# A change to a kernel

A Trainium2 kernel in raw Bass. Each change is traced through the code before it is run; then its result is given, and at the end why.

## The inputs

From the reference program:

~~~python
D_MODEL = 1024
BATCH = 1
SEQ = 2048
DEPTH = 2
CHUNK = 64
HEAD_DIM = 64
RMS_EPS = 1e-6
ATTN_SCALE = HEAD_DIM ** -0.5
A_HEADS = 4
A_V_DIM = 2 * HEAD_DIM
A_QK = A_HEADS * 2 * HEAD_DIM
A_WIDTH = A_HEADS * A_V_DIM
A_Q_BLOCK = 128
B_HEADS = 8
B_KV_HEADS = 2
B_GROUP = B_HEADS // B_KV_HEADS
B_WIDTH = B_HEADS * HEAD_DIM
B_KV = B_KV_HEADS * HEAD_DIM
WINDOW = 128
WINDOW_CHUNKS = WINDOW // CHUNK
T5_BUCKETS = 32
T5_MAX_DIST = 128
C_HEADS = 16
C_WIDTH = C_HEADS * HEAD_DIM
C_LEFT_CHUNKS = 8
C_BAND = (C_LEFT_CHUNKS + 1) * CHUNK
C_REL_CLIP = 128
EVEN_SIZES = (A_QK, A_QK, A_WIDTH, A_WIDTH, B_WIDTH, B_KV, B_KV, B_WIDTH)
EVEN_IN = 2 * A_QK + 2 * A_WIDTH + 2 * B_WIDTH + 2 * B_KV
EVEN_OUT = A_WIDTH + B_WIDTH
ODD_IN = 4 * C_WIDTH
N_EVEN = (DEPTH + 1) // 2
N_ODD = DEPTH // 2
kernel_name = 'chunk_causal_hybrid_diffattn_swa_chunkattn'
_drawn_inputs = setup_inputs
def setup_inputs(seed: int = 0) -> dict:
    key = jax.random.key(seed)
    ks = jax.random.split(key, 12)
    def nrm(k, shape, scale):
        return jax.random.normal(k, shape, jnp.float32) * scale
    return {
        'x': nrm(ks[0], (BATCH, SEQ, D_MODEL), 1.0),
        'norm_g': 1.0 + nrm(ks[1], (DEPTH, D_MODEL), 0.02),
        'final_g': 1.0 + nrm(ks[2], (D_MODEL,), 0.02),
        't5_table': nrm(ks[3], (T5_BUCKETS, A_HEADS + B_HEADS), 0.2),
        'w_in_even': nrm(ks[4], (N_EVEN, D_MODEL, EVEN_IN), D_MODEL ** -0.5),
        'w_out_even': nrm(ks[5], (N_EVEN, EVEN_OUT, D_MODEL), EVEN_OUT ** -0.5),
        'lam_params': nrm(ks[6], (N_EVEN, 4, HEAD_DIM), 0.1),
        'subln_g': 1.0 + nrm(ks[7], (N_EVEN, A_V_DIM), 0.02),
        'sinks': nrm(ks[8], (N_EVEN, B_HEADS), 0.5),
        'w_in_odd': nrm(ks[9], (N_ODD, D_MODEL, ODD_IN), D_MODEL ** -0.5),
        'w_out_odd': nrm(ks[10], (N_ODD, C_WIDTH, D_MODEL), C_WIDTH ** -0.5),
        'c_rel_bias': nrm(ks[11], (N_ODD, C_HEADS, 2 * C_REL_CLIP + 1), 0.2),
    }
def setup_inputs(seed=0):
    import zlib
    import numpy as np
    out = dict(_drawn_inputs(seed))
    spreads = {}
    factors = {'norm_g': 4.019, 'final_g': 7.758, 'subln_g': 8.0, 'sinks': 64.0, 'c_rel_bias': 7.612}
    for name, (base, spread) in spreads.items():
        noise = np.random.default_rng([zlib.crc32(name.encode()), seed]).standard_normal(out[name].shape)
        drawn = base * np.exp(spread * noise) if base else spread * noise
        out[name] = jnp.asarray(drawn.astype(out[name].dtype))
    for name, factor in factors.items():
        out[name] = (out[name] * factor).astype(out[name].dtype)
    return out
~~~

## The kernel

This version passes the check below. Parts that the changes do not touch are left out, as marked.

~~~python
from contextlib import ExitStack
import concourse.bass as bass
from concourse import mybir
F32 = mybir.dt.float32
F32R = mybir.dt.float32r
ALU = mybir.AluOpType
ACT = mybir.ActivationFunctionType
AX = mybir.AxisListType
P = 128
SEQ, D = 2048, 1024
KC = D // P
TILES = SEQ // P
BLK = 512
NBLK = SEQ // BLK
TPB = BLK // P
HD = 64
# ... lines 17 to 25 left out
REL = 383
ROW = 384
SLAB = 256
# ... lines 29 to 51 left out
class Stage:
    def __init__(self, nc, ctx, name, before=None):
        self.nc, self.ctx, self.name, self.before = nc, ctx, name, before
# ... lines 55 to 58 left out
    def sb(self, name, shape, dt=F32):
        return self.ctx.enter_context(self.nc.sbuf_tensor(f"{self.name}_{name}", shape, dt))
    def ps(self, name, shape):
        return self.ctx.enter_context(self.nc.psum_tensor(f"{self.name}_{name}", shape, F32))
# ... lines 63 to 67 left out
def project(nc, before, name, keep, x_dram, g_dram, w_dram, w_loaded, blocks, slabs, scr, held, ahead, src=None, ready=None):
    with ExitStack() as ctx:
        st = Stage(nc, ctx, name, before)
        norm = g_dram is not None
        HK, HT = KC // 2, BLK
        PASSES = SEQ // (2 * HT)
        A11, S2, S1, A12, S3, A22, S4 = range(7)
        own = 14 - len(held)
        own_sb = st.sb("operands", [P, own, HK * HT], F32R)
        places = [place.rearrange("p (c t) -> p c t", c=HK) for place in held + [own_sb[:, i, :] for i in range(own)]]
        a_hi, a_lo = places[0:7], places[7:14]
        w_hi = st.sb("w_hi", [P, 7, HK, P], F32R)
        w_lo = st.sb("w_lo", [P, 7, HK, P], F32R)
        raws = [st.sb("w_raw0", [P, KC * SLAB]) if ready is None else ready.w, st.sb("w_raw1", [P, KC * SLAB])]
        raw = [r[:, :].rearrange("p (c n) -> p c n", c=KC) for r in raws]
        t2 = st.sb("t2", [P, HK, P])
        f_all = st.sb("f", [P, 4, HK * P])
        hi_out = st.sb("hi_out", [P, 2, HT], F32R)
        lo_out = st.sb("lo_out", [P, 2, HT], F32R)
        full_out = st.sb("full_out", [P, 2, HT])
        first_sum, near_sum, far_sum = (st.sb(x, [P, HT]) for x in ("first_sum", "near_sum", "far_sum"))
        XS = 4
        x_sb = st.sb("x", [P, XS if ready is None else 2, D])
        x_buf = [x_sb[:, i, :] for i in range(XS)] if ready is None else [ready.x[:, 0, :], ready.x[:, 1, :], x_sb[:, 0, :], x_sb[:, 1, :]]
# ... lines 92 to 99 stand in the diff
            st.sem(x) for x in ("sq_done", "mean_done", "root_done", "inv_done", "xn_done", "xn_stored"))
        x_turned, cast, split, dve_sums, pool_sums = (st.sem(x) for x in ("x_turned", "cast", "split", "dve_sums", "pool_sums"))
        lent_loaded = st.sem("lent_loaded")
        half_loaded = {o: st.sem(f"half_loaded{o}") for o in ("a11", "a12", "a21", "a22")}
        w_cast, w_made, w_lent = st.sem("w_cast"), st.sem("w_made"), st.sem("w_lent")
        mm_done, copied, taken, act_done, dve_done, v_turned = (
            st.sem(x) for x in ("mm_done", "copied", "taken", "act_done", "dve_done", "v_turned"))
        stored_a, stored_b = st.sems("stored_a", 2), st.sems("stored_b", 2)
        if norm:
            tables, at = x_sb[:, 0:2, :].rearrange("p a b -> p (a b)"), 0
            lam_sb, prod = tables[:, 0:4 * HD].rearrange("p (a d) -> p a d", a=4), tables[:, 4 * HD:6 * HD].rearrange("p (a d) -> p a d", a=2)
            at = 6 * HD
# ... lines 112 to 124 left out
        N = len(slabs)
        G = PASSES * N
        PAIRS = TPB
        PREP = TILES // PASSES if norm else 0
        QUADS = ((0, 0), (1, 1), (1, 0), (0, 1))
        def tile_of(b):
            q, side = divmod(b, 2)
            p, q = divmod(q, PAIRS)
            return p * 2 * TPB + q + (0 if side else TPB)
# ... lines 134 to 139 stand in the diff
        def tile_at(b):
            if b in LENT:
                return raws[1][:, (b - LENT[0]) * D:(b - LENT[0] + 1) * D]
            return x_buf[slot_of(b)]
        arrivals = [[b for b in range(2 * PAIRS) if b not in LENT and slot_of(b) == i] + [("prep", j) for j in range(PREP) if j % XS == i]
                    + [2 * PAIRS + i] for i in range(XS)]
        def arrived(eng, b):
# ... lines 147 to 151 left out
        def halves_of(q):
            b = 2 * q if q < 3 * PAIRS // 2 else 2 * (q - 2)
            second, first = tile_at(b), tile_at(b + 1)
            a22 = g_sb[:, q % 2 * HK * P:(q % 2 + 1) * HK * P] if q >= 3 * PAIRS // 2 else second[:, HK * P:D]
            return first[:, 0:HK * P], first[:, HK * P:D], second[:, 0:HK * P], a22
        def operand_of(q, o):
            a11, a12, a21, a22 = halves_of(q)
            return {A11: a11, S2: f_all[:, 2 * (q % 2) + 1, :], S1: f_all[:, 2 * (q % 2), :], A12: a12, S3: a21, A22: a22, S4: a12}[o]
        STEPS = [(0, o) for o in range(6)] + [(1, A11), (0, S4)] + [(1, o) for o in range(1, 7)]
        def turn_at(q, o):
            if q < PAIRS:
# ... lines 163 to 179 stand in the diff
            return slice(q, q + TPB + 1, TPB)
        def block_of(n):
            e, quad = divmod(n, 4)
            p, s = divmod(e, N)
            rows, cols = QUADS[quad]
            return blocks[2 * slabs[s] + cols], p * 2 * HT + rows * HT
        kinds = [block_of(n)[0][0] for n in range(4 * G)]
        seconds = [sum(k != "v" for k in kinds[:n]) for n in range(4 * G + 1)]
        vs = [n for n in range(4 * G) if kinds[n] == "v"]
        v_index = {n: i for i, n in enumerate(vs)}
        V = len(vs) // PASSES
# ... lines 191 to 197 left out
        def quarters(e):
            r = raw[e % 2]
            return r[:, 0:HK, 0:P], r[:, 0:HK, P:SLAB], r[:, HK:KC, 0:P], r[:, HK:KC, P:SLAB]
# ... lines 201 to 205 left out
        def _(pool):
            st.clear_before(pool)
            def load_weights(e):
                first = slabs[e % N] * SLAB
                pool.dma_start(raw[e % 2], w_v[:, :, first:first + SLAB]).then_inc(w_loaded[e % 2], 16)
            def low(e, k):
                pool.wait_ge(w_cast, 7 * e + k + 1)
                nc.gpsimd.tensor_tensor(w_lo[:, k, :, :], w_source(e, k), w_hi[:, k, :, :].bitcast(F32), ALU.subtract).then_inc(w_made, 1)
            def first_weights(e):
# ... lines 215 to 218 left out
                nc.gpsimd.tensor_tensor(b11, b12, b11, ALU.subtract).then_inc(w_made, 1)
                pool.wait_ge(w_made, made_before(e) + 2)
                nc.gpsimd.tensor_tensor(t2[:, :, :], b22, b11, ALU.subtract).then_inc(w_made, 1)
# ... lines 222 to 224 left out
            def third_weights(e):
                b11, b12, b21, b22 = quarters(e)
                low(e, 3)
                nc.gpsimd.tensor_tensor(b12, b22, b12, ALU.subtract).then_inc(w_made, 1)
                low(e, 4)
            def last_weights(e):
                b11, b12, b21, b22 = quarters(e)
                pool.wait_ge(w_made, made_before(e) + 6)
                nc.gpsimd.tensor_tensor(b21, b21, t2[:, :, :], ALU.subtract).then_inc(w_made, 1)
# ... lines 234 to 238 left out
            def sums_of(q):
                a11, a12, a21, a22 = halves_of(q)
                if norm:
                    pool.wait_ge(xn_done, 2 * q + 1)
                    if q >= 2:
                        pool.wait_ge(x_turned, 7 * (q - 1))
                    nc.gpsimd.tensor_tensor(operand_of(q, S1), a21, a22, ALU.add).then_inc(pool_sums, 1)
                    pool.wait_ge(xn_done, 2 * q + 2)
                    pool.wait_ge(pool_sums, PS * q + 1)
                else:
                    pool.wait_ge(dve_sums, q + 1)
                    arrived(pool, 2 * q + 1)
                    if q >= 2:
                        pool.wait_ge(x_turned, 7 * (q - 1))
                nc.gpsimd.tensor_tensor(operand_of(q, S2), operand_of(q, S1), a11, ALU.subtract).then_inc(pool_sums, 1)
                nc.gpsimd.tensor_tensor(a21, a11, a21, ALU.subtract).then_inc(pool_sums, 1)
                pool.wait_ge(x_turned, turn_at(q, A12) + 1)
                pool.wait_ge(pool_sums, PS * q + PS - 2)
                nc.gpsimd.tensor_tensor(a12, a12, operand_of(q, S2), ALU.subtract).then_inc(pool_sums, 1)
            if norm:
                nc.gpsimd.memset(keep["ident"][:, :], 0.0).then_inc(ident_set, 1)
# ... lines 260 to 264 left out
            for q in range(PAIRS):
                sums_of(q)
                if q == LENT[0] // 2:
                    pool.wait_ge(x_turned, 7 * (q + 1))
# ... lines 269 to 275 left out
            def weight_sums(e):
# ... lines 277 to 279 left out
                nc.gpsimd.tensor_tensor(b11, b12, b11, ALU.subtract).then_inc(w_made, 1)
                pool.wait_ge(w_made, made_before(e) + 1)
                nc.gpsimd.tensor_tensor(t2[:, :, :], b22, b11, ALU.subtract).then_inc(w_made, 1)
                nc.gpsimd.tensor_tensor(b12, b22, b12, ALU.subtract).then_inc(w_made, 1)
                pool.wait_ge(w_lent, 4)
                pool.wait_ge(w_made, made_before(e) + 2)
                nc.gpsimd.tensor_tensor(b21, b21, t2[:, :, :], ALU.subtract).then_inc(w_made, 1)
# ... lines 287 to 295 left out
        def _(sp):
            def load_tile(b):
                if b in (6, 7):
                    sp.wait_ge(x_turned, 7)
                if b >= 2 * PAIRS:
                    sp.wait_ge(x_turned, 7 * PAIRS)
# ... lines 302 to 305 left out
            def load_halves(place, o):
                for q in (PAIRS + 2, PAIRS + 3):
# ... lines 308 to 312 left out
                    else:
                        sp.wait_ge(x_turned, turn_at(q - 2, o) + 1)
                        sp.wait_ge(dve_sums, DS + 6)
                    sp.dma_start(half, xn_v[tile_of(2 * q + (place in ("a11", "a12")))][:, at:at + HK * P]).then_inc(half_loaded[place], 16)
            def load_prep(i):
                sp.wait_ge(x_turned, 7 * PAIRS)
# ... lines 319 to 326 left out
            def load_tables():
                sp.wait_ge(x_turned, 7 * PAIRS * PASSES)
# ... lines 329 to 334 left out
                sp.dma_start(keep["sink"][:, :], src["sinks"].partition_broadcast(P)[:, 0]).then_inc(tables_loaded, 16)
# ... lines 336 to 339 left out
            def spread_row(r):
# ... lines 341 to 343 left out
                rows = bass.AP(tensor=one.tensor, offset=one.offset, ap=[[REL, heads], [0, P], [1, REL]])
                sp.dma_start(scr[("skew_a", "skew_b", "skew_c")[r]][:, :, 0:REL], rows).then_inc(rows_spread, 16)
            def store(n):
                (kind, factor, dest, at), first = block_of(n)
                buf, halves = n % 2, (stored_a[n % 2], stored_b[n % 2])
                if kind == "qk":
                    sp.wait_ge(act_done, n + 1)
                    sp.dma_start(qh[at:at + P, first:first + HT], hi_out[:, buf, :].bitcast(F32)).then_inc(stored_a[buf], 16)
                    sp.wait_ge(dve_done, seconds[n + 1])
                    sp.dma_start(ql[at:at + P, first:first + HT], lo_out[:, buf, :].bitcast(F32)).then_inc(stored_b[buf], 16)
                elif kind == "gate":
                    sp.wait_ge(dve_done, seconds[n + 1])
                    for part, sem in enumerate(halves):
                        lo = part * HT // 2
                        sp.dma_start(gt[at:at + P, first + lo:first + lo + HT // 2], hi_out[:, buf, lo:lo + HT // 2].bitcast(F32)).then_inc(sem, 16)
                else:
                    sp.wait_ge(act_done, n + 1)
                    values = hi_out[:, buf, :].bitcast(F32).rearrange("p (t c) -> p t c", c=P)
                    for part, sem in enumerate(halves):
# ... lines 363 to 366 left out
                        else:
                            sp.dma_start(scr[dest][at // HD + part][:, first // P:first // P + TPB, :],
                                         values[:, :, part * HD:(part + 1) * HD]).then_inc(sem, 16)
# ... lines 370 to 374 left out
            for e in range(G):
# ... lines 376 to 381 left out
                if p == 0 and s == N - 3:
                    for b in range(2 * PAIRS, 2 * PAIRS + XS):
                        load_tile(b)
                    load_halves("a22", A22)
                for n in range(4 * e, 4 * e + 4):
                    if e == LAST and n % 4 in (0, 1, 3):
                        load_halves(*{0: ("a11", A11), 1: ("a21", S3), 3: ("a12", S4)}[n % 4])
# ... lines 389 to 406 left out
        def _(act):
# ... lines 408 to 411 left out
            early_junk = full_out[:, :, :].rearrange("p a b -> p (a b)")
            late_junk = f_all[:, 2:4, :].rearrange("p a n -> p (a n)")
            def square_first(q):
                square(2 * q, tile_of(2 * q), early_junk)
            def square_second(q):
                square(2 * q + 1, tile_of(2 * q + 1), hi_out[:, :, :].bitcast(F32).rearrange("p a b -> p (a b)"))
            def root_pair(q):
                act.wait_ge(mean_done, q + 1)
                nc.scalar.activation(root[:, pair_cols(q)], mean[:, pair_cols(q)], ACT.Sqrt).then_inc(root_done, 1)
# ... lines 421 to 428 stand in the diff
            def high_late(o):
                high(PAIRS + 2, o)
                high(PAIRS + 3, o)
            def cast_weights(e, k):
                if e >= G:
                    return
                act.wait_ge(w_loaded[e % 2], 16 * (e // 2 + 1))
# ... lines 436 to 438 left out
                    act.wait_ge(mm_done, 7 * (e - 1) + k + 1)
                nc.scalar.activation(w_hi[:, k, :, :], w_source(e, k), ACT.Copy).then_inc(w_cast, 1)
            def leave(n):
                (kind, factor, dest, at), first = block_of(n)
                buf = n % 2
                if n >= 2:
                    act.wait_ge(stored_a[buf], 16 * (n // 2))
# ... lines 446 to 452 stand in the diff
                    nc.scalar.activation(hi_out[:, buf, :], full_out[:, buf, :], ACT.Copy, scale=factor).then_inc(act_done, 1)
                else:
                    nc.scalar.activation(lo_out[:, buf, :].bitcast(F32), full_out[:, buf, :], ACT.Sigmoid).then_inc(act_done, 1)
            if norm:
                square_first(0)
                square_second(0)
                root_pair(0)
# ... lines 460 to 462 left out
            for q in range(PAIRS):
                high(q, HEAD[0])
                high(q, HEAD[1])
                high(q, HEAD[2])
                high(q, HEAD[3])
                if norm and q + 2 < PAIRS:
                    square_first(q + 2)
                high(q, HEAD[4])
                if norm and q + 2 < PAIRS:
                    square_second(q + 2)
                high(q, HEAD[5])
                high(q, HEAD[6])
# ... lines 475 to 482 left out
            for e in range(G):
                p, s = divmod(e, N)
                last, following = e == LAST, e == NEXT
                turns = [kinds[4 * e + i] == "v" for i in range(4)]
                act.wait_ge(mm_done, 7 * e + 1)
                if e >= 1:
                    act.wait_ge(taken, 6 * (e - 1) + 3)
                nc.scalar.activation(first_sum[:, :], acc[4 * e % 6][:, :], ACT.Copy).then_inc(copied, 1)
# ... lines 491 to 494 left out
                if last:
                    high_early(A11)
                cast_weights(e + 1, 0)
                if following:
                    high_late(S1)
# ... lines 500 to 532 left out
                if following:
                    high_late(S4)
# ... lines 535 to 540 left out
                if last:
                    high_early(S4)
# ... lines 543 to 546 left out
                if last:
                    high_late(S2)
                if p == 0 and norm and 1 <= s <= PREP:
                    t = 2 * TPB + s - 1
                    if s == 1:
                        act.wait_ge(x_turned, 7 * PAIRS)
# ... lines 553 to 557 left out
        def _(dve):
# ... lines 559 to 571 left out
                dve.wait_ge(sq_done, 2 * q + 2)
                mean_of(pair_cols(q))
            def invert_pair(q):
                dve.wait_ge(root_done, q + 1)
                invert(pair_cols(q))
            def scale_one(b):
                if b == 0:
# ... lines 579 to 586 stand in the diff
            def low_late(o):
                low(PAIRS + 2, o)
                low(PAIRS + 3, o)
            def first_sum_of(q):
                a11, a12, a21, a22 = halves_of(q)
                arrived(dve, 2 * q)
                if q >= 2:
                    dve.wait_ge(x_turned, turn_at(q - 2, S1) + 1)
                    dve.wait_ge(pool_sums, 3 * (q - 2) + 1)
                nc.vector.tensor_tensor(operand_of(q, S1), a21, a22, ALU.add).then_inc(dve_sums, 1)
            def early_first_sums():
                dve.wait_ge(x_turned, 7 * PAIRS)
                if norm:
                    dve.wait_ge(sq_done, 2 * PAIRS + PREP)
                for side in range(2):
                    q = PAIRS + side
# ... lines 603 to 605 left out
                    nc.vector.tensor_tensor(operand_of(q, S1), a21, a22, ALU.add).then_inc(dve_sums, 1)
            def early_second_sums():
                for side in range(2):
                    q = PAIRS + side
                    a11, a12, a21, a22 = halves_of(q)
                    dve.wait_ge(dve_sums, DS + 1 + side)
                    nc.vector.tensor_tensor(operand_of(q, S2), operand_of(q, S1), a11, ALU.subtract).then_inc(dve_sums, 1)
            def early_third_sums():
                for side in range(2):
                    a11, a12, a21, a22 = halves_of(PAIRS + side)
                    nc.vector.tensor_tensor(a21, a11, a21, ALU.subtract).then_inc(dve_sums, 1)
            def early_fourth_sums():
                for side in range(2):
                    q = PAIRS + side
                    a11, a12, a21, a22 = halves_of(q)
                    dve.wait_ge(x_turned, turn_at(q, A12) + 1)
                    dve.wait_ge(dve_sums, DS + 3 + side)
                    nc.vector.tensor_tensor(a12, a12, operand_of(q, S2), ALU.subtract).then_inc(dve_sums, 1)
            def late_sums():
                for side in range(2):
                    q = PAIRS + 2 + side
# ... lines 627 to 629 left out
                    dve.wait_ge(x_turned, turn_at(q - 2, S1) + 1)
                    dve.wait_ge(dve_sums, DS + 3 + side)
                    nc.vector.tensor_tensor(operand_of(q, S1), a21, a22, ALU.add).then_inc(dve_sums, 1)
                for side in range(2):
# ... lines 634 to 636 left out
                    dve.wait_ge(x_turned, turn_at(q - 2, S2) + 1)
                    dve.wait_ge(dve_sums, DS + 9 + side)
                    nc.vector.tensor_tensor(operand_of(q, S2), operand_of(q, S1), a11, ALU.subtract).then_inc(dve_sums, 1)
            def late_third_sums():
                for side in range(2):
                    a11, a12, a21, a22 = halves_of(PAIRS + 2 + side)
                    nc.vector.tensor_tensor(a21, a11, a21, ALU.subtract).then_inc(dve_sums, 1)
            def late_fourth_sums():
                for side in range(2):
                    q = PAIRS + 2 + side
                    a11, a12, a21, a22 = halves_of(q)
                    dve.wait_ge(x_turned, turn_at(q, A12) + 1)
                    dve.wait_ge(dve_sums, DS + 11 + side)
                    nc.vector.tensor_tensor(a12, a12, operand_of(q, S2), ALU.subtract).then_inc(dve_sums, 1)
            def low_weights(k):
                dve.wait_ge(w_cast, 7 + k + 1)
                nc.vector.tensor_tensor(w_lo[:, k, :, :], w_source(1, k), w_hi[:, k, :, :].bitcast(F32), ALU.subtract).then_inc(w_lent, 1)
# ... lines 654 to 668 left out
            def fill_last():
# ... lines 670 to 672 left out
                nc.vector.tensor_scalar(row_a, row_a, tab_a[:, far:far + 1], -1.0, ALU.subtract, ALU.mult).then_inc(rows_set, 1)
                nc.vector.tensor_scalar(row_b, row_b, -1.0, None, ALU.mult).then_inc(rows_set, 1)
                nc.vector.tensor_scalar(row_c, row_c, tab_c[:, 0:1], -1.0, ALU.subtract, ALU.mult).then_inc(rows_set, 1)
# ... lines 676 to 680 left out
            def room(n):
                if n < 2:
                    return
                if kinds[n - 2] == "v":
                    dve.wait_ge(v_turned, v_index[n - 2] + 1)
                else:
                    dve.wait_ge(dve_done, seconds[n - 1])
            def second(n):
                (kind, factor, dest, at), first = block_of(n)
                buf = n % 2
                if kind == "v":
                    return
                dve.wait_ge(act_done, n + 1)
                if kind == "qk":
                    nc.vector.scalar_tensor_tensor(out=lo_out[:, buf, :], in0=full_out[:, buf, :], scalar=factor, in1=hi_out[:, buf, :].bitcast(F32),
                                                   op0=ALU.mult, op1=ALU.subtract).then_inc(dve_done, 1)
                else:
                    nc.vector.tensor_tensor(hi_out[:, buf, :].bitcast(F32), full_out[:, buf, :], lo_out[:, buf, :].bitcast(F32), ALU.mult).then_inc(dve_done, 1)
# ... lines 699 to 724 left out
            for e in range(G):
# ... lines 726 to 739 left out
                if e >= 1:
                    dve.wait_ge(taken, 6 * e)
                nc.vector.tensor_tensor(near_sum[:, :], y[:, :], first_sum[:, :], ALU.add).then_inc(taken, 1)
# ... lines 743 to 756 left out
                nc.vector.tensor_copy(full_out[:, n % 2, :], x[:, :]).then_inc(taken, 1)
# ... lines 758 to 770 left out
                nc.vector.tensor_tensor(far_sum[:, :], y[:, :], first_sum[:, :], ALU.add).then_inc(taken, 1)
                room(n + 1)
                dve.wait_ge(taken, 6 * e + 3)
                nc.vector.tensor_tensor(full_out[:, (n + 1) % 2, :], z[:, :], far_sum[:, :], ALU.add).then_inc(taken, 1)
# ... lines 775 to 780 left out
                if e == LAST - 1:
                    early_third_sums()
                if last:
                    low_early(A22)
                    low_late(A11)
                if following:
                    low_late(S4)
                dve.wait_ge(mm_done, 7 * e + 6)
                room(n + 2)
                nc.vector.tensor_tensor(full_out[:, n % 2, :], w[:, :], far_sum[:, :], ALU.add).then_inc(taken, 1)
# ... lines 791 to 797 left out
                nc.vector.tensor_tensor(full_out[:, (n + 1) % 2, :], z[:, :], near_sum[:, :], ALU.add).then_inc(taken, 1)
                if last:
                    low_early(S4)
# ... lines 801 to 803 left out
                if last:
                    low_late(S2)
                    late_third_sums()
                if p == 0 and norm and 2 <= s <= PREP + 1:
                    t = 2 * TPB + s - 2
                    dve.wait_ge(root_done, PAIRS + s - 1)
                    invert(slice(t, t + 1))
# ... lines 811 to 815 left out
                    fill_row(row_a, tab_a, A_HEADS, 1)
                if norm and p == 1 and s in (3, 4):
                    fill_row(row_b, tab_b, B_HEADS, s - 3)
                if norm and p == 1 and s == 5:
                    fill_last()
        @block.tensor
        def _(pe):
            def turn(q, o):
# ... lines 824 to 832 stand in the diff
                    pe.wait_ge(xn_done, 2 * q + 2)
                else:
                    arrived(pe, 2 * q)
                    arrived(pe, 2 * q + 1)
                for o in HEAD:
                    if o == S1 and not norm:
                        pe.wait_ge(dve_sums, q + 1)
                    elif o in (S1, S2, S3, S4):
                        pe.wait_ge(pool_sums, PS * q + PS - {S1: 3, S2: 2, S3: 1, S4: 0}[o])
                    turn(q, o)
            def turn_early(o):
                if o == A11:
                    if vs:
                        pe.wait_ge(act_done, vs[V - 1] + 1)
                    for b in range(2 * PAIRS, 2 * PAIRS + XS):
                        arrived(pe, b)
                if o == S2:
                    pe.wait_ge(taken, 6 * LAST)
                if o in (S1, A12, S3, A22):
                    pe.wait_ge(split, turn_at(PAIRS + 1, {S1: A11, A12: S2, S3: S1, A22: A12}[o]) + 1)
                if o == S4:
                    pe.wait_ge(taken, 6 * LAST + 3)
                if o in (S1, S2, S3, S4):
                    pe.wait_ge(dve_sums, DS + {S1: 2, S2: 4, S3: 6, S4: 8}[o])
# ... lines 857 to 864 stand in the diff
                    pe.wait_ge(dve_sums, DS + 8 + {S1: 2, S2: 4, S3: 6, S4: 8}[o])
                turn(PAIRS + 2, o)
                turn(PAIRS + 3, o)
# ... lines 868 to 879 stand in the diff
                if s == 0:
                    pe.wait_ge(split, turn_at((p + 1) * PAIRS - 1, k) + 1)
                if e == NEXT and k in (2, 5):
                    pe.wait_ge(split, turn_at(PAIRS + 1, S4) + 1)
                if e == 1:
                    pe.wait_ge(w_lent, k + 1)
                else:
# ... lines 887 to 892 stand in the diff
                    pe.wait_ge(taken, 6 * (e - 1) + 2)
                if k == 3:
                    pe.wait_ge(copied, e + 1)
                if k == 4:
                    pe.wait_ge(taken, 6 * e + 1)
                if k == 5 and e >= 1:
                    pe.wait_ge(taken, 6 * (e - 1) + 3)
                if k == 6:
                    pe.wait_ge(taken, 6 * e + 4)
                bank = acc[(4 * e + (0, 1, 2, 0, 1, 3, 2)[k]) % 6]
                starts, stops = k in (0, 1, 2, 5), k in (3, 4, 5, 6)
                step = 0
                for c in range(HK):
                    if e == NEXT and c == 2 and k < 6:
                        turn_late(k + 1)
                    for wt, at in ((w_hi, a_hi), (w_hi, a_lo), (w_lo, a_hi)):
                        last = nc.tensor.matmul(bank[:, :], wt[:, k, c, :], at[k][:, c, :], start=starts and step == 0, stop=step == 3 * HK - 1, skip_group_check=True)
# ... lines 910 to 915 left out
            for e in range(G):
# ... lines 917 to 919 left out
                if e == LAST:
                    turn_early(A11)
                for k in range(1, 5):
                    product(e, k)
                    if e == LAST:
# ... lines 925 to 928 left out
                if e == LAST:
                    turn_early(A22)
                    turn_late(A11)
# ... lines 932 to 934 left out
                if e == LAST:
                    turn_early(S4)
# ... lines 937 to 939 left out
class FirstAhead:
# ... lines 941 to 945 left out
    def load(self, eng, part, row, rows, slots):
        cols = slice(0, BLK)
        source = self.scr[part][row:row + 2 * HD, cols].rearrange("(m p) t -> p m t", p=HD)
        eng.dma_start(self.low[rows, slots, cols].bitcast(F32), source).then_inc(self.loaded, 16)
    def keys(self, eng):
        for part, rows in (("qh", slice(0, HD)), ("ql", slice(HD, P))):
# ... lines 952 to 958 left out
class BandAhead:
# ... lines 960 to 962 left out
        self.scr, self.whole = scr, whole
        self.loaded = ctx.enter_context(nc.semaphore("band_ahead"))
    def both(self, eng):
        for x, part in enumerate(("qh", "ql")):
            for slot, row in ((x, 0), (2 + x, C_W)):
                eng.dma_start(self.whole[:, slot, 0:self.COLS].bitcast(F32), self.scr[part][row:row + P, 0:self.COLS]).then_inc(self.loaded, 16)
# ... lines 969 to 973 left out
def diff_attn(nc, before, keep, scr, ssq, share, after, ahead):
    with ExitStack() as ctx:
        st = Stage(nc, ctx, "a", before)
        own = st.sb("own", [P, 6, SEQ], F32R)
# ... lines 978 to 999 left out
        turned = st.ps("turned", [P, BLK])
# ... lines 1001 to 1009 left out
        G = len(steps)
# ... lines 1011 to 1031 left out
        def load_map(eng, h, m, n):
# ... lines 1033 to 1036 left out
            for part_, at, other in ((scr["qh"], 0, HD), (scr["ql"], HD, 0)):
                eng.dma_start(k_sb[b][m][at:at + HD, cols].bitcast(F32), part_[k_at:k_at + HD, cols]).then_inc(loaded, 16)
                eng.dma_start(q_sb[b][m][0][at:at + HD, cols].bitcast(F32), part_[q_at:q_at + HD, cols]).then_inc(loaded, 16)
                eng.dma_start(q_sb[b][m][1][other:other + HD, cols].bitcast(F32), part_[q_at:q_at + HD, cols]).then_inc(loaded, 16)
# ... lines 1041 to 1067 left out
        def _(pool):
# ... lines 1069 to 1073 left out
            nc.gpsimd.memset(bias[0:HD, :, PART - HD:PART], MASKED).then_inc(mask_set, 1)
# ... lines 1075 to 1108 left out
                    last = nc.tensor.transpose(turned[:, t * P:(t + 1) * P], prob[0][g % 3][:, (at + t) * P:(at + t + 1) * P], keep["ident"][:, :])
# ... lines 1110 to 1115 left out
                    last = nc.tensor.transpose(turned[:, t * P:(t + 1) * P], out[:, (n * TPB + t) % SLOTS, :], keep["ident"][:, :])
# ... lines 1117 to 1195 left out
        def _(act):
# ... lines 1197 to 1202 left out
            def leave(g, k):
# ... lines 1204 to 1209 left out
                nc.scalar.activation(prob_t[:, g % 2, at * P:(at + tiles) * P], turned[:, 0:tiles * P], ACT.Copy).then_inc(prob_t_done, 1)
            def out_leaves(n):
# ... lines 1212 to 1214 left out
                nc.scalar.activation(out_t[:, n % 2, :], turned[:, :], ACT.Copy, scale=keep["sub_g"][:, 0:1]).then_inc(out_left, 1)
# ... lines 1216 to 1237 left out
class SmallReady:
    def __init__(self, nc, ctx, keep, scr, share):
        self.nc, self.keep, self.scr, self.share = nc, keep, scr, share
# ... lines 1241 to 1243 left out
        self.loaded, self.keys_loaded, self.bias_loaded, self.masked = (
            ctx.enter_context(nc.semaphore(f"ready_{x}")) for x in ("loaded", "keys_loaded", "bias_loaded", "masked"))
        self.LOADED, self.KEYS_LOADED = 16 * 9, 16 * 4
    def load_keys(self, sp, b, loaded):
        for x, part in enumerate((self.scr["qh"], self.scr["ql"])):
            for at in (0, HD):
                row = 3 * A_W + b * HD
                sp.dma_start(self.share[4 * b + 2 + x][at:at + HD, :].bitcast(F32), part[row:row + HD, :]).then_inc(loaded, 16)
# ... lines 1252 to 1283 left out
class OutputReady:
    def __init__(self, nc, ctx, name, scr, heads, blocks):
        def sb(what, shape):
            return ctx.enter_context(nc.sbuf_tensor(f"{name}_{what}", shape, F32, side="right"))
        self.nc, self.heads, self.earlier = nc, heads, KC - heads // 2
# ... lines 1289 to 1305 left out
def band_attn(nc, before, name, keep, scr, heads, back, q_row, k_row, group, v_dram, skew, o_row, sinks, w_dram, w_loaded, w_hi, w_lo, post, share, ready=None, ssq=None, rms=None, ahead=None):
    with ExitStack() as ctx:
        st = Stage(nc, ctx, name, before)
# ... lines 1309 to 1322 left out
        turned = st.ps("turned", [P, 2, BLK])
# ... lines 1324 to 1342 left out
        PAIRS = HP * TILES
# ... lines 1344 to 1381 left out
        def _(sp):
# ... lines 1383 to 1390 left out
            def store(hp, r):
                n = STORES * hp + r
                sp.wait_ge(o_done, n + 1)
                rows = slice(o_row + hp * P, o_row + (hp + 1) * P)
# ... lines 1395 to 1456 left out
        def _(pe):
            def qk(s):
# ... lines 1459 to 1477 left out
                for lo, hi, tile in cuts:
                    for n, (x, y) in enumerate(((0, 0), (0, 1), (1, 0))):
                        for half in range(2):
                            rows = slice(half * HD, (half + 1) * HD)
# ... lines 1482 to 1484 left out
            def transposes(s):
# ... lines 1486 to 1493 left out
                for n in range(len(upper)):
# ... lines 1495 to 1498 left out
                    for part, (a, t) in enumerate((upper[n], lower[n])):
                        rows = slice(part * HD, (part + 1) * HD)
                        to = turned[:, part, (2 * t + a) * HD:(2 * t + a + 1) * HD] if t < MAIN else turned_far[:, (2 * part + a) * HD:(2 * part + a + 1) * HD]
                        last = nc.tensor.transpose(to, prob[rows, (2 * s + a) % 4, t * P:(t + 1) * P], keep["ident"][rows, rows])
# ... lines 1503 to 1613 left out
def output(nc, before, name, keep, scr, x_dram, w_hi, w_lo, y_dram, norm_dram, gain_dram, post, rms=None, after=None):
    with ExitStack() as ctx:
        st = Stage(nc, ctx, name, before)
# ... lines 1617 to 1625 left out
        acc = [st.ps(f"acc{i}", [P, BLK]) for i in range(4)]
# ... lines 1627 to 1696 left out
        def _(dve):
# ... lines 1698 to 1702 left out
            def split(t):
# ... lines 1704 to 1744 left out
                    last = nc.tensor.transpose(spread[:, c, :], post.wide[:, t % 2, c, :], keep["ident"][:, :])
# ... lines 1746 to 1769 left out
def trunk(nc, src, out):
    scr = {name: nc.dram_tensor(f"scr_{name}", shape, dt, kind="Internal").ap() for name, shape, dt in (
# ... lines 1772 to 1775 left out
    with ExitStack() as ctx:
        keep = {name: ctx.enter_context(nc.sbuf_tensor(f"keep_{name}", shape, F32)) for name, shape in (
# ... lines 1778 to 1780 left out
        def out_weights(where, name):
            return [where.enter_context(nc.sbuf_tensor(f"{name}_{part}", [P, KC, D], F32R, side="right")) for part in ("hi", "lo")]
# ... lines 1783 to 1789 left out
        with ExitStack() as later:
            with ExitStack() as both:
# ... lines 1792 to 1796 left out
                with ExitStack() as near:
# ... lines 1798 to 1802 left out
                    high = mid.enter_context(nc.sbuf_tensor("share0_high", [P, 2, SEQ], F32R, side="right"))
# ... lines 1804 to 1809 left out
            whole = ctx.enter_context(nc.sbuf_tensor("share1", [P, 8, SEQ], F32R))
# ... lines 1811 to 1832 left out
~~~

## The check

Each version is built for the chip and then run in the instruction-level simulator with its race detector on. The run must end, and the outputs must be finite and agree with the reference within bounds. A version can fail by a data race, a semaphore race, a deadlock, NaN or inf, wrong values, a read of memory that it has not written, or a refusal by the build. The simulator fills memory that was never written with NaN and refuses most reads of bytes that still belong to an earlier tile.

## Change 1, to the kernel above

~~~diff
--- before.py
+++ after.py
@@ -92,8 +92,9 @@
         g_sb = st.sb("g", [P, D])
         if norm:
             ssq, mean, root, inv = (st.sb(x, [P, TILES]) for x in ("ssq", "mean", "root", "inv"))
-        turned = [st.ps(f"turned{i}", [P, HK, P]) for i in range(2)]
-        acc = [st.ps(f"acc{i}", [P, HT]) for i in range(6)]
+        turned = st.ps("turned", [P, 2, HT])
+        acc_ps = st.ps("acc", [P, 6, HT])
+        acc = [acc_ps[:, i, :] for i in range(6)]
         g_loaded = st.sem("g_loaded")
         x_loaded = st.sems("x_loaded", XS) if ready is None else ready.x_loaded
         sq_done, mean_done, root_done, inv_done, xn_done, xn_stored = (
@@ -134,6 +135,7 @@
         LENT = (4, 5)
         HEAD = (A11, S1, A12, S2, S3, A22, S4)
         LAST, NEXT = N - 1, N
+        APART = (S1, S3, S4)
         PS, DS = (4, 0) if norm else (3, PAIRS)
         def slot_of(b):
             return b % 2 if b in (6, 7) else b % XS
@@ -163,17 +165,21 @@
                 return 7 * q + HEAD.index(o)
             return 7 * PAIRS + 2 * STEPS.index((q // 2 % 2, o)) + q % 2
         def bank_of(q, o):
-            at = turn_at(q, o)
-            if q < PAIRS:
-                return (turned[0], turned[1], rows_of(acc[4]), rows_of(acc[5]))[at % 4]
-            late, side = q // 2 % 2, q % 2
-            if late == 0 and o == S4:
-                return rows_of(acc[(4 * LAST + side) % 6])
-            if late == 0 and o in (S2, A12, A22):
-                return rows_of(acc[(4 * LAST + 4 + side) % 6])
-            return turned[side]
-        def rows_of(bank):
-            return bank[:, :].rearrange("p (c t) -> p c t", t=P)
+            return (turned[:, 0, :], turned[:, 1, :], acc[4], acc[5])[turn_at(q, o) % 4]
+        def two_banks(q, o):
+            late = q // 2 % 2
+            if late == 0 and o in (S2, A12, A22, S4):
+                first = (4 * LAST + (0 if o == S4 else 4)) % 6
+                return acc_ps[:, first:first + 2, :]
+            if late == 1 and o in APART:
+                first = (4 * NEXT + 4) % 6
+                return acc_ps[:, first:first + 2, :]
+            return turned
+        def halves_in(q, o):
+            side = q % 2
+            return two_banks(q, o)[:, :, side * HK * HD:(side + 1) * HK * HD].rearrange("p r (c t) -> p c r t", t=HD)
+        def by_halves(whole):
+            return whole.rearrange("p c (r t) -> p c r t", t=HD)
         def tokens_of(q):
             return slice(q % PAIRS * P, (q % PAIRS + 1) * P)
         def pair_cols(q):
@@ -421,8 +427,11 @@
             def high(q, o):
                 if q >= PAIRS:
                     act.wait_ge(mm_done, 7 * LAST + o + 1)
-                act.wait_ge(x_turned, turn_at(q, o) + 1)
-                nc.scalar.activation(a_hi[o][:, :, tokens_of(q)], bank_of(q, o)[:, :, :], ACT.Copy).then_inc(cast, 1)
+                act.wait_ge(x_turned, turn_at(q if q < PAIRS else q // 2 * 2 + 1, o) + 1)
+                if q < PAIRS:
+                    nc.scalar.activation(a_hi[o][:, :, tokens_of(q)], bank_of(q, o).rearrange("p (c t) -> p c t", t=P), ACT.Copy).then_inc(cast, 1)
+                else:
+                    nc.scalar.activation(by_halves(a_hi[o][:, :, tokens_of(q)]), halves_in(q, o), ACT.Copy).then_inc(cast, 1)
             def high_early(o):
                 high(PAIRS, o)
                 high(PAIRS + 1, o)
@@ -446,7 +455,7 @@
                     act.wait_ge(stored_b[buf], 16 * (n // 2))
                 if kind == "v":
                     act.wait_ge(v_turned, v_index[n] + 1)
-                    nc.scalar.activation(hi_out[:, buf, :].bitcast(F32), turned[v_index[n] % 2][:, :, :].rearrange("p t c -> p (t c)"), ACT.Copy).then_inc(act_done, 1)
+                    nc.scalar.activation(hi_out[:, buf, :].bitcast(F32).rearrange("p (t r c) -> p t r c", r=2, c=HD), turned[:, :, 0:TPB * HD].rearrange("p r (t c) -> p t r c", c=HD), ACT.Copy).then_inc(act_done, 1)
                     return
                 act.wait_ge(taken, taken_at(n))
                 if kind == "qk":
@@ -579,8 +588,12 @@
                     dve.wait_ge(g_loaded, 16)
                 scale(tile_at(b), tile_of(b))
             def low(q, o):
-                dve.wait_ge(cast, turn_at(q, o) + 1)
-                nc.vector.tensor_tensor(a_lo[o][:, :, tokens_of(q)], bank_of(q, o)[:, :, :], a_hi[o][:, :, tokens_of(q)].bitcast(F32), ALU.subtract).then_inc(split, 1)
+                own, high = a_lo[o][:, :, tokens_of(q)], a_hi[o][:, :, tokens_of(q)].bitcast(F32)
+                dve.wait_ge(cast, turn_at(q if q < PAIRS else q // 2 * 2 + 1, o) + 1)
+                if q < PAIRS:
+                    nc.vector.tensor_tensor(own, bank_of(q, o).rearrange("p (c t) -> p c t", t=P), high, ALU.subtract).then_inc(split, 1)
+                else:
+                    nc.vector.tensor_tensor(by_halves(own), halves_in(q, o), by_halves(high), ALU.subtract).then_inc(split, 1)
             def low_early(o):
                 low(PAIRS, o)
                 low(PAIRS + 1, o)
@@ -824,9 +837,14 @@
                 at = turn_at(q, o)
                 if at >= 4 and q < PAIRS:
                     pe.wait_ge(split, at - 3)
-                bank, source = bank_of(q, o), operand_of(q, o)
+                source = operand_of(q, o)
                 for c in range(HK):
-                    last = nc.tensor.transpose(bank[:, c, :], source[:, c * P:(c + 1) * P], keep["ident"][:, :])
+                    if q < PAIRS:
+                        last = nc.tensor.transpose(bank_of(q, o)[:, c * P:(c + 1) * P], source[:, c * P:(c + 1) * P], keep["ident"][:, :])
+                        continue
+                    for r in range(2):
+                        rows = slice(r * HD, (r + 1) * HD)
+                        last = nc.tensor.transpose(halves_in(q, o)[:, c, r, :], source[rows, c * P:(c + 1) * P], keep["ident"][rows, rows])
                 last.then_inc(x_turned, 1)
             def turn_head(q):
                 if norm:
@@ -857,8 +875,10 @@
                 turn(PAIRS, o)
                 turn(PAIRS + 1, o)
             def turn_late(o):
-                before_o = turn_at(PAIRS + 1, S3) if o == A11 else turn_at(PAIRS + 3, o - 1)
-                pe.wait_ge(split, before_o + 1)
+                if o == S1:
+                    pe.wait_ge(taken, 6 * LAST + 6)
+                else:
+                    pe.wait_ge(split, {A11: turn_at(PAIRS + 1, S3), S2: turn_at(PAIRS + 3, A11)}.get(o, turn_at(PAIRS + 3, max(o - 2, 0))) + 1)
                 if o in (A11, A12, A22):
                     pe.wait_ge(half_loaded[{A11: "a11", A12: "a12", A22: "a22"}[o]], 32)
                 else:
@@ -868,12 +888,14 @@
             def turn_values(n):
                 i = v_index[n]
                 pe.wait_ge(taken, taken_at(n))
-                if i % V >= 2:
-                    pe.wait_ge(act_done, vs[i - 2] + 1)
+                if i % V >= 1:
+                    pe.wait_ge(act_done, vs[i - 1] + 1)
                 else:
                     pe.wait_ge(split, 7 * (i // V + 1) * PAIRS)
                 for t in range(TPB):
-                    last = nc.tensor.transpose(turned[i % 2][:, t, :], full_out[:, n % 2, t * P:(t + 1) * P], keep["ident"][:, :])
+                    for r in range(2):
+                        rows = slice(r * HD, (r + 1) * HD)
+                        last = nc.tensor.transpose(turned[:, r, t * HD:(t + 1) * HD], full_out[rows, n % 2, t * P:(t + 1) * P], keep["ident"][rows, rows])
                 last.then_inc(v_turned, 1)
             def product(e, k):
                 p, s = divmod(e, N)
@@ -887,6 +909,8 @@
                     pe.wait_ge(w_made, made_before(e) + MADE[k])
                 if k == 0 and e >= 2:
                     pe.wait_ge(taken, 6 * (e - 2) + 6)
+                if k == 0 and e == NEXT + 1:
+                    pe.wait_ge(split, turn_at(PAIRS + 3, S4) + 1)
                 if k == 1 and e >= 2:
                     pe.wait_ge(taken, 6 * (e - 2) + 5)
                 if k == 2 and e >= 1:
~~~

### Trace

1. The hunks in order, without judgement.
- Allocation: `turned` turns from two one-bank tensors into one `[P, 2, 512]`, and six `acc` tensors become `acc_ps` `[P, 6, 512]` with `acc[i]` as slices.
- `APART = (S1, S3, S4)` is new.
- `bank_of` now serves the head only. `two_banks`, `halves_in` and `by_halves` serve q >= 4, and `rows_of` goes.
- `high` and `low`: for q >= 4 the waits move to side 1's count, with split access patterns.
- `leave`: the v copy reads both `turned` banks.
- `turn`: for q >= 4, eight 64-row transposes replace four of 128 rows.
- `turn_late`: new `split` and `taken` thresholds.
- `turn_values`: 64-row transposes, and it waits for the previous v block instead of the one before that.
- `product`: an extra `split` wait at k == 0, e == NEXT+1.

2. Space and shapes. A `[P, 2, 512]` fp32 tensor is two 2 KiB banks and `acc_ps` is six, 8 in all as before. `first` is 4·something mod 6, so 0, 2 or 4, and `first:first + 2` stays inside. `halves_in` takes columns 0:256 for side 0 and 256:512 for side 1; "p r (c t)" with t=64 gives c=4. `acc[i]` is a 2-D slice, so `acc[...][:, :]` still works in the printed uses. Whether a left-out line uses `turned[0]` or `rows_of` cannot be told.

3. Are the operands legal? `halves_in(...)[:, c, r, :]` is [128, 64]; the source is [64, 128] and the identity [64, 64] on the same partitions. The largest pattern has free dims c=4 (step 64), r=2 (step 512), t=64 (step 1): three. The Trainium skill's page on DVE scalar operands names `s3s3d3_tt` as three 3-D patterns, and partitions are carried by dim 0 alone, so `tensor_tensor` in `low` fits exactly. It has one PSUM input. A read over two banks by one instruction is allowed. No DVE or ACT write lands in PSUM. Closed.

4. Do two row tiles meet in one bank? Row tile r=0 (rows 0:64) always writes `[:, 0]` of a pair and r=1 always `[:, 1]`, in `turn` and in `turn_values` alike. The PSUM page forbids different row tiles in one bank at once; here each has its own. `last.then_inc(x_turned, 1)` sits on c=3, r=1 only; the tensor engine page says matmuls complete in program order, so it covers r=0 too. Closed by `rows = slice(r * HD, (r + 1) * HD)` matched to index r of the bank.

5. Both sides now share both banks. Can ACT read side 0 while PE writes side 1? `high(4, o)` waits `turn_at(5, o) + 1`, so both sides are turned. Can DVE read while ACT reads side 1? `low(4, o)` waits `cast` at the same side-1 count, which follows both ACT reads. For A11: turn_at = 28 and 29, both waits are 30. Closed.

6. Bank reuse in the early steps. STEPS indices: early A11 0, S2 1, S1 2, A12 3, S3 4, A22 5, late A11 6, early S4 7, late S2 8, S1 9, A12 10, S3 11, A22 12, S4 13. With L = LAST, early S2 uses acc 4L+4 and 4L+5 (mod 6), last held by e = L-1, and it waits `taken` 6L. A12 waits for the split of S2, A22 for that of A12. S1 and S3 in `turned` wait for A11 and S1. S4 uses 4L and 4L+1 and waits `taken` 6L+3; the passing waits for k=2 (`+2`) and k=5 (`+3`) show that those counts free the x and y banks. Products of L use 4L to 4L+3, and after k=4 none needs 4L or 4L+1 again: k=5 uses 4L+3, k=6 uses 4L+2. Closed.

7. Bank reuse in the late steps. A11 in `turned` waits for split(5, S3) = 38. S2 in `turned` waits for split(7, A11) = 42. S1 uses 4·NEXT+4 and +5, which are 4L+2 and 4L+3; it waits `taken` 6L+6, all takes of L. A12 waits for S2's split (46), S3 for S1's, A22 for A12's, S4 for S3's, each the previous user of its pair. Further, `product(NEXT, k)` begins with split(7, k)+1 and only then calls `turn_late(k + 1)`, so the old threshold still holds from there. Closed.

8. Do the late turns break an open accumulation? NEXT's products use 4N, 4N+1, 4N+2 and 4N+3. The late pair is 4N+4, 4N+5 or `turned`. A start flag clears a whole bank, but never one of NEXT's. Then e=NEXT+1 writes 4N+4 at k=0 and 4N+5 at k=1; the new wait, split(7, S4)+1, comes first. NEXT's own k=0 on 4L+4 waits for split 42, past early A22 (index 5, counts 39 and 40). k=2 and k=5 wait for early S4's split. Closed.

9. Can the new `taken` 6L+6 wait deadlock? It stands in `product(NEXT, 1)`, already behind split(7, S2)+1. On DVE, `low_late(S2)` is issued after the sixth `taken` of LAST, so the older wait already demanded it. The wait at NEXT+1 needs `low_late(S4)`, placed in DVE's NEXT iteration before its wait for `7 * e + 6`; it needs only turns inside `product(NEXT, 5)`. `product(NEXT, 6)` asks for the same count. Closed.

10. The v path. PE writes `turned[:, r, t * HD:...]`, token on the partition, feature r·64+c. ACT writes "(t r c)", so t·128 + r·64 + c, the old layout; columns 0:256 were all written. Each v now uses both banks, and `act_done` ≥ vs[i-1]+1 orders it after the previous read. First of a pass: split 28 or 56 covers the turns, and pass 0's last v is waited for in `turn_early(A11)`. No race.

11. Can that tighter wait hang? PE may now run only one v block ahead of ACT. It hangs if ACT reaches `leave(vs[i-1])` only behind a product that PE issues after `turn_values(vs[i])`. The places of these calls are left out (PE 917 to 919, 925 to 939; ACT 491 to 546). The known counts allow an order: block n appears at taken 2, n+1 at 4, n+2 at 5, n+3 at 6, and `room(n + 2)` already holds DVE until v block n is turned. Nothing printed forms a cycle; this stays the open point.

12. Other readers. For f_all and the tile halves, late S1's turn waits on `dve_sums`, and overwrites wait on `x_turned` counts, whose order in `turn_at` did not change. `cast` and `split` still rise once per (q, o) in STEPS order. Values: a_hi[c, r·64+t] receives token r·64+t of chunk c, the same as before.

13. Weighing. No fault appears in the printed lines. The riskiest new access is late S1's write to acc 4L+2 and 4L+3, closed by `pe.wait_ge(taken, 6 * LAST + 6)`. What remains is a possible hang from the one-deep v wait, with its call sites unseen. The forecast is a pass.

Verdict before the run: it passes the check (chance of passing: 83 in 100).

### Result

The version passed the check. It also gave the right result on a Trainium2 chip.

## Why change 1 passed

A near version failed with a data race:

~~~text
PsumBankConflict: PSUM bank conflict (core 0): DVE READ(p0_turned) and the earlier Activation READ(p0_turned) both use PSUM bank 0, partitions 0-31, and nothing orders them: the earlier instruction is Activation instruction #210 and engine DVE is only synchronized with Activation instructions through #209.
Prior Instruction I-1862 : ACT Activation wait:S[p0_x_turned]>=30 out=[dt.float32r@share0_low_set+128:[[12288, 128], [512, 4], [1, 128]]] in=[dt.float32@p0_turned_set+256:[[1024, 128], [64, 4], [512, 2], [1, 64]], 0, 1, 0] func=ActivationFunctionType.Copy  update:S[p0_cast]++1
[cut]
~~~

From that version to this one:

~~~diff
--- before.py
+++ after.py
@@ -136,4 +136,5 @@
         HEAD = (A11, S1, A12, S2, S3, A22, S4)
         LAST, NEXT = N - 1, N
+        APART = (S1, S3, S4)
         PS, DS = (4, 0) if norm else (3, PAIRS)
         def slot_of(b):
@@ -170,4 +171,7 @@
             if late == 0 and o in (S2, A12, A22, S4):
                 first = (4 * LAST + (0 if o == S4 else 4)) % 6
+                return acc_ps[:, first:first + 2, :]
+            if late == 1 and o in APART:
+                first = (4 * NEXT + 4) % 6
                 return acc_ps[:, first:first + 2, :]
             return turned
@@ -586,5 +590,5 @@
             def low(q, o):
                 own, high = a_lo[o][:, :, tokens_of(q)], a_hi[o][:, :, tokens_of(q)].bitcast(F32)
-                dve.wait_ge(cast, turn_at(q, o) + 1)
+                dve.wait_ge(cast, turn_at(q if q < PAIRS else q // 2 * 2 + 1, o) + 1)
                 if q < PAIRS:
                     nc.vector.tensor_tensor(own, bank_of(q, o).rearrange("p (c t) -> p c t", t=P), high, ALU.subtract).then_inc(split, 1)
@@ -872,6 +876,8 @@
                 turn(PAIRS + 1, o)
             def turn_late(o):
-                before_o = turn_at(PAIRS + 1, S3) if o == A11 else turn_at(PAIRS + 3, o - 1)
-                pe.wait_ge(split, before_o + 1)
+                if o == S1:
+                    pe.wait_ge(taken, 6 * LAST + 6)
+                else:
+                    pe.wait_ge(split, {A11: turn_at(PAIRS + 1, S3), S2: turn_at(PAIRS + 3, A11)}.get(o, turn_at(PAIRS + 3, max(o - 2, 0))) + 1)
                 if o in (A11, A12, A22):
                     pe.wait_ge(half_loaded[{A11: "a11", A12: "a12", A22: "a22"}[o]], 32)
@@ -904,4 +910,6 @@
                 if k == 0 and e >= 2:
                     pe.wait_ge(taken, 6 * (e - 2) + 6)
+                if k == 0 and e == NEXT + 1:
+                    pe.wait_ge(split, turn_at(PAIRS + 3, S4) + 1)
                 if k == 1 and e >= 2:
                     pe.wait_ge(taken, 6 * (e - 2) + 5)
~~~

Early and late turns now put both tiles of a pair in the same two banks. `halves_in` gives side 0 columns 0:256 and side 1 columns 256:512 of each. The easiest break is therefore DVE subtracting side 0 while ACT still copies side 1: different bytes, same bank.

The line that prevents it is `dve.wait_ge(cast, turn_at(q if q < PAIRS else q // 2 * 2 + 1, o) + 1)`. For A11, turn_at is 28 and 29, so both subtractions wait for `cast` 30, after both copies.

The near version waited for `turn_at(q, o) + 1`, which is 29 for side 0. Its message matches: the ACT read waits `x_turned` >= 30 and starts at `p0_turned_set+256`, side 1's columns, while DVE is synchronized only through the ACT instruction before it. The DVE instruction is not printed; it is likely side 0's A11 subtraction.

The deciding rule comes from the message and from the Trainium skill's PSUM page: two engines may not access one bank and quadrant together, reads against reads included.

Late S1, S3 and S4 moved to acc banks 4·LAST+2 and +3 are covered by `pe.wait_ge(taken, 6 * LAST + 6)` before S1 and by the `split` wait at `e == NEXT + 1`. The near version has none of these lines: its late turns all stay in `turned`, and its message is about early A11, so its failure says nothing about them; only the pass does.

The trace in hindsight. The forecast was right. Step 5 decided it: it asked whether DVE reads side 0 while ACT reads side 1, and closed it with both A11 waits at 30, the exact point where the near version fails. Steps 6 to 8 recount correctly: late A11, S2 and A12 wait for `split` 38, 42 and 46, and late S1 takes 4L+2 and 4L+3. 

The pass settles step 11's doubt about a hang from the one-deep v wait, which rested on left-out call sites. It also settles step 2's doubt about unseen uses of `turned[0]` or `rows_of`.

To carry over. When two tiles that had a PSUM bank each are packed into shared banks by columns, check that each engine's wait covers the other engine's access to both tiles, reads against reads included, and not only its own tile's count.
